# A change to a kernel

A Trainium2 kernel in Tile. Each change is traced through the code before it is run; then its result is given, and at the end why.

## The inputs

From the reference program:

~~~python
D_MODEL = 2048
BATCH = 1
SEQ = 256
DEPTH = 1
CTX_LEN = 256
GRID_W = 64
ATTN_HEADS = 8
ATTN_HEAD_DIM = 64
ATTN_VALUE_DIM = 2 * ATTN_HEAD_DIM
ATTN_WIDTH = ATTN_HEADS * ATTN_VALUE_DIM
QK_WIDTH = 2 * ATTN_HEADS * ATTN_HEAD_DIM
ROPE_THETA = 10000.0
Q_BLOCK = 128
POOL_WINDOWS = (2, 4, 8, 16)
POOL_GROUPS = len(POOL_WINDOWS)
POOL_WIDTH = D_MODEL // 2
POOL_GROUP_DIM = POOL_WIDTH // POOL_GROUPS
N_BRANCHES = 2
D_FF = 4 * D_MODEL
EPS = 1e-6
Q_OFF = 0
K_OFF = Q_OFF + QK_WIDTH
V_OFF = K_OFF + QK_WIDTH
P_OFF = V_OFF + ATTN_WIDTH
G_OFF = P_OFF + POOL_WIDTH
IN_WIDTH = G_OFF + N_BRANCHES * D_MODEL
kernel_name = "hybrid_diffattn_pool_dit_layer"
_drawn_inputs = setup_inputs
def setup_inputs(seed: int = 0) -> dict:
    key = jax.random.key(seed)
    ks = jax.random.split(key, 24)
    f32 = jnp.float32
    def nrm(k, shape, scale):
        return jax.random.normal(k, shape, f32) * scale
    return {
        "x": nrm(ks[0], (BATCH, SEQ, D_MODEL), 1.0),
        "c": nrm(ks[1], (BATCH, D_MODEL), 1.0),
        "ctx": nrm(ks[2], (BATCH, CTX_LEN, D_MODEL), 1.0),
        "c_ctx": nrm(ks[3], (D_MODEL,), 1.0),
        "w_mod": nrm(ks[4], (DEPTH, D_MODEL, 6 * D_MODEL), D_MODEL ** -0.5),
        "b_mod": nrm(ks[5], (DEPTH, 6 * D_MODEL), 0.02),
        "norm_attn_w": 1.0 + nrm(ks[6], (DEPTH, D_MODEL), 0.1),
        "w_in": nrm(ks[7], (DEPTH, D_MODEL, IN_WIDTH), D_MODEL ** -0.5),
        "q_norm_w": 1.0 + nrm(ks[8], (DEPTH, ATTN_HEAD_DIM), 0.1),
        "k_norm_w": 1.0 + nrm(ks[9], (DEPTH, ATTN_HEAD_DIM), 0.1),
        "lambda_q1": nrm(ks[10], (DEPTH, ATTN_HEAD_DIM), 0.1),
        "lambda_k1": nrm(ks[11], (DEPTH, ATTN_HEAD_DIM), 0.1),
        "lambda_q2": nrm(ks[12], (DEPTH, ATTN_HEAD_DIM), 0.1),
        "lambda_k2": nrm(ks[13], (DEPTH, ATTN_HEAD_DIM), 0.1),
        "subln_w": 1.0 + nrm(ks[14], (DEPTH, ATTN_VALUE_DIM), 0.1),
        "pool_w": nrm(ks[15], (DEPTH, POOL_GROUPS, POOL_GROUP_DIM, POOL_GROUP_DIM), POOL_GROUP_DIM ** -0.5),
        "pool_scale": 1.0 + nrm(ks[16], (DEPTH, POOL_WIDTH), 0.1),
        "w_a_up": nrm(ks[17], (DEPTH, ATTN_WIDTH, D_MODEL), ATTN_WIDTH ** -0.5),
        "w_b_up": nrm(ks[18], (DEPTH, POOL_WIDTH, D_MODEL), POOL_WIDTH ** -0.5),
        "w_o": nrm(ks[19], (DEPTH, D_MODEL, D_MODEL), D_MODEL ** -0.5),
        "norm_mlp_w": 1.0 + nrm(ks[20], (DEPTH, D_MODEL), 0.1),
        "w_ff1": nrm(ks[21], (DEPTH, D_MODEL, D_FF), D_MODEL ** -0.5),
        "w_ff2": nrm(ks[22], (DEPTH, D_FF, D_MODEL), D_FF ** -0.5),
    }
def setup_inputs(seed=0):
    import zlib
    import numpy as np
    out = dict(_drawn_inputs(seed))
    spreads = {}
    factors = {'q_norm_w': 4.508,
     'k_norm_w': 3.719,
     'lambda_q1': 200.0,
     'lambda_q2': 158.096,
     'lambda_k2': 8.0}
    for name, (base, spread) in spreads.items():
        noise = np.random.default_rng([zlib.crc32(name.encode()), seed]).standard_normal(out[name].shape)
        drawn = base * np.exp(spread * noise) if base else spread * noise
        out[name] = __import__('jax').numpy.asarray(drawn.astype(out[name].dtype))
    for name, factor in factors.items():
        out[name] = (out[name] * factor).astype(out[name].dtype)
    return out
~~~

## The kernel

This version passes the check below.

~~~python
import math
from functools import partial
from contextlib import ExitStack
import numpy as np
import concourse.bass as bass
import concourse.tile as tile
from concourse import mybir
from concourse._compat import with_exitstack
F32 = mybir.dt.float32
F32R = mybir.dt.float32r
AF = mybir.ActivationFunctionType
ALU = mybir.AluOpType
AX = mybir.AxisListType
P = 128
D = 2048
KT = D // P
T = 256
NH = 8
EPS = 1e-6
LAM0 = 0.8 - 0.6 * math.exp(0.0)
SQ_MAX = 3.39e38
SUM_MAX = 3.385e38
EVERY = 4.4
WINDOWS = (2, 4, 8, 16)
PRM = {}
_o = 0
for _n, _w in (("ident", 128), ("c", 16), ("cc", 16), ("bca", 16), ("bsa", 16), ("nw", 16),
               ("pscale", 8), ("subln", 1), ("edge", 60), ("quads", 2)):
    PRM[_n] = (_o, _o + _w)
    _o += _w
PRM_W = _o
PRQ = {}
_o = 0
for _n, _w in (("cos", 128), ("sin", 128), ("wq", 64), ("wk", 64), ("lq1", 64), ("lk1", 64),
               ("lq2", 64), ("lk2", 64)):
    PRQ[_n] = (_o, _o + _w)
    _o += _w
PRQ_W = _o
@with_exitstack
def layer(ctx: ExitStack, tc, a, out):
    nc = tc.nc
    pool = ctx.enter_context(tc.tile_pool(name="sb", bufs=1))
    psum = ctx.enter_context(tc.tile_pool(name="ps", bufs=8, space=bass.MemoryType.PSUM))
    pe, gp = nc.tensor, nc.gpsimd
    pin = tc.keep_in_program_order
    ordered = [False]
    ordered_pe = [False]
    class Engine:
        def __init__(self, engine, flag):
            self.engine = engine
            self.flag = flag
        def __getattr__(self, name):
            emit = getattr(self.engine, name)
            return (lambda *a, **k: pin(emit(*a, **k))) if self.flag[0] else emit
    act, vec, pe, sp = Engine(nc.scalar, ordered), Engine(nc.vector, ordered), Engine(nc.tensor, ordered_pe), nc.sync
    def bank(name):
        return psum.tile([P, 512], F32, tag="ps", name=name)
    def work(name, shape=None, dt=F32):
        return pool.tile(shape or [P, 512], dt, tag="w2", name=name, bufs=9)
    def s16(name, shape, dt=F32):
        return pool.tile(shape, dt, tag="s16", name=name, bufs=7)
    def s8(name, shape, dt=F32):
        return pool.tile(shape, dt, tag="s8", name=name, bufs=2)
    def small(name, n):
        return pool.tile([P, 16], F32, tag="sm", name=name, bufs=12)[:, 0:n]
    def pairtile(name):
        return s16(name, [P, 2, 8, T], F32R)
    late = [None]
    credit = [0.0]
    credit_rate = [0.0]
    waiting = []
    def later(n, fn):
        waiting.append([n, fn])
    def tick():
        for w in waiting:
            w[0] -= 1
        while waiting:
            due = [w for w in waiting if w[0] <= 0]
            if not due:
                break
            waiting.remove(due[0])
            due[0][1]()
    def flush():
        while waiting:
            waiting.pop(0)[1]()
    def raw_chunk(src, n=1024):
        raw = pool.tile([P, n], F32, tag="raw", name="raw", bufs=5)
        sp.dma_start(raw, src)
        return raw
    def chain(*gens):
        for g in gens:
            yield from g
    stream = []
    def plan(name, *idx, rate=0.0):
        stream.append(((name,) + idx, rate))
    for f in range(KT):
        for i in range(4):
            plan("w_m", f, i)
            if (f, i) == (9, 0):
                plan("prq")
        if f % 2 == 0:
            plan("w_k", 0, f // 2)
            plan("w_q", 0, f // 2)
        if f == 1:
            for i in range(4):
                plan("cT", i)
    for n, g, rate in (("w_v", 0, 1.5), ("w_q", 1, 1.0), ("w_k", 1, 1.5), ("w_v", 1, 1.5)):
        for ch in range(8):
            plan(n, g, ch, rate=rate)
    for g in range(4):
        for i in range(4):
            plan("w_p", 2 * g + i // 2, i % 2, rate=1.0)
            if g > 1 and i == 1:
                plan("pool_w", g - 2)
    for g in range(4):
        for n, nk in (("w_gb_in", 8), ("w_b", 4), ("w_ga_in", 8), ("w_a", 4)):
            for ch in range(nk):
                plan(n, g, ch, rate=0.42)
                if g == 0 and n == "w_gb_in" and ch in (1, 7):
                    plan("pool_w", 2 if ch == 1 else 3)
    for g in range(4):
        for ch in range(8):
            plan("w_o", g, ch, rate=0.25 if g < 3 else 0.0)
            if g == 0:
                plan("x", ch // 4, ch % 4)
    for b in range(9):
        if b == 0:
            for k in range(KT):
                plan("w_ff1a", k, rate=0.25 if k > 3 else 0.0)
        elif b < 8:
            for i in range(16):
                plan("w_ff1", 8 * b - 8 + i // 2, i % 2, rate=0.25)
        for g in range(4 if b > 0 else 0):
            for ch in range(4):
                plan("w_ff2", b - 1, g, ch, rate=0.25)
    AHEAD = 2
    FIRST_AHEAD = 3
    x1s = []
    first = []
    def x1_tile():
        if not x1s:
            x1s.append(s16("x1", [P, 2, D]))
        return x1s[0]
    loaded = []
    done = [0]
    wide = [None]
    def mod_raw(f, i):
        if f % 2 == 0:
            return pool.tile([P, 1024], F32, tag="raw", name="raw", bufs=5)
        if i > 1:
            return pool.tile([P, 1024], F32, tag="aT", name="raw", bufs=2)
        if i == 0:
            wide[0] = s8("raw", [P, 2, 1024])
        return wide[0][:, i, :]
    def load_next():
        key, rate = stream[len(loaded)]
        src = a[key[0]]
        for i in key[1:]:
            src = src[i]
        if key[0] == "prq":
            nc.sync.dma_start(prq, src)
            loaded.append((key, None, None))
            return
        if key[0] in ("cT", "x"):
            dst = cT[:, 4 * key[1]:4 * key[1] + 4, :] if key[0] == "cT" else x1_tile()[:, key[1], key[2] * 512:key[2] * 512 + 512]
            nc.sync.dma_start(dst, src)
            loaded.append((key, None, None))
            return
        n = src.shape[-1]
        if key[0] == "w_m":
            raw = mod_raw(*key[1:])
            sp.dma_start(raw, src)
            loaded.append((key, raw, raw))
            return
        raw = raw_chunk(src, n)
        if key == ("w_ff1a", 0):
            hi, lo = (pool.tile([P, n], F32R, tag="aT", name=nm, bufs=2) for nm in ("hi0", "lo0"))
        elif key == ("w_ff1a", 1):
            halves = [[work(nm, dt=F32R) for nm in ("hi1", "lo1")] for _ in range(2)]
            for h in range(2):
                split(*halves[h], raw[:, h * 512:h * 512 + 512])
            loaded.append((key, *zip(*halves)))
            return
        elif key[:2] == ("w_k", 0):
            if not first:
                first.append(s16("first", [P, 4, 1024], F32R))
            i = 2 * (key[2] % 2)
            hi, lo = first[0][:, i, :], first[0][:, i + 1, :]
        else:
            hi = pool.tile([P, n], F32R, tag="whi", name="whi", bufs=3)
            lo = pool.tile([P, n], F32R, tag="wlo", name="wlo", bufs=3)
        act.copy(hi, raw)
        vec.tensor_sub(lo, raw, hi.bitcast(F32))
        loaded.append((key, hi, lo))
        credit[0] += rate
        credit_rate[0] = rate
        while credit[0] >= 1.0:
            credit[0] -= 1.0
            if late[0] is not None:
                next(late[0], None)
    def wchunk(*key, ahead=AHEAD):
        while len(loaded) < min(done[0] + 1 + ahead, len(stream)) or loaded[done[0]][1] is None:
            if loaded and done[0] < len(loaded) and loaded[done[0]][1] is None:
                done[0] += 1
                continue
            load_next()
        got, hi, lo = loaded[done[0]]
        assert got == key, (got, key)
        loaded[done[0]] = None
        done[0] += 1
        tick()
        return hi, lo
    def split(hi, lo, src):
        act.copy(hi, src)
        vec.tensor_sub(lo, src, hi.bitcast(F32))
    def mm3(o, l_hi, l_lo, r_hi, r_lo, start, stop):
        pe.matmul(o, l_hi, r_hi, start=start, stop=False)
        pe.matmul(o, l_hi, r_lo, start=False, stop=False)
        pe.matmul(o, l_lo, r_hi, start=False, stop=stop)
    def rsq(v, n, div, tag=None):
        mk = (lambda nm: small(nm, n)) if n <= 16 else (lambda nm: work(nm, [P, n]))
        y = mk(tag or "rq_y")
        pin(act.activation(y, v, AF.Ln, scale=div * 2.0 ** -64, bias=epsb))
        act.activation(y, y, AF.Exp, scale=-0.5, bias=ebias)
        t = mk("rq_t")
        vec.scalar_tensor_tensor(t, y, -0.5 * div, y, ALU.mult, ALU.mult)
        vec.scalar_tensor_tensor(t, v, EPS / div, t, ALU.add, ALU.mult)
        vec.scalar_tensor_tensor(y, t, 1.5, y, ALU.add, ALU.mult)
        return y
    prm = pool.tile([P, PRM_W], F32, tag="prm", name="prm")
    prq = s8("prq", [P, PRQ_W])
    nc.sync.dma_start(prm, a["prm"])
    xT = s16("xT", [P, KT, T])
    cT = s16("cT", [P, KT, T])
    for i in range(4):
        nc.sync.dma_start(xT[:, 4 * i:4 * i + 4, :], a["xT"][i])
    def pr(name):
        lo, hi = PRM[name]
        return prm[:, lo:hi]
    def pq(name):
        lo, hi = PRQ[name]
        return prq[:, lo:hi]
    ident = pr("ident")
    ones = pool.tile([P, P], F32R, tag="ones", name="ones")
    vec.memset(ones.bitcast(F32), 1.0)
    ebias = pool.tile([P, 1], F32, tag="ebias", name="ebias")
    vec.memset(ebias, -32.0 * math.log(2.0))
    epsb = pool.tile([P, 1], F32, tag="epsb", name="epsb")
    vec.memset(epsb, EPS * 2.0 ** -64)
    mean = pool.tile([P, P], F32, tag="mean", name="mean")
    vec.memset(mean, 1.0 / P)
    sg = work("sg", [P, 32])
    act.activation(sg, prm[:, PRM["c"][0]:PRM["cc"][1]], AF.Sigmoid)
    tc.keep_in_program_order(act.preload_act_table_set("natural_log_exp_and_others"))
    sil = pool.tile([P, 2, KT], F32, tag="sil", name="sil")
    vec.tensor_mul(sil.rearrange("p a k -> p (a k)"), sg, prm[:, PRM["c"][0]:PRM["cc"][1]])
    cv = work("cv", [P, KT, 32])
    vec.memset(cv, 0.0)
    vec.tensor_copy(cv[:, :, 0:2], sil.rearrange("p a k -> p k a"))
    quads = pr("quads")
    vec.tensor_scalar(pr("bca"), pr("bca"), 1.0, None, ALU.add)
    bias2 = prm[:, PRM["bca"][0]:PRM["bsa"][1]].rearrange("p (a k) -> p a k", a=2)
    tabs = pool.tile([P, 4, 2, 64], F32, tag="tabs", name="tabs")
    wkt = pool.tile([P, 64], F32, tag="wkt", name="wkt")
    nlam = pool.tile([P, 1], F32, tag="nlam", name="nlam")
    sub8 = pool.tile([P, 1], F32, tag="sub8", name="sub8")
    vec.tensor_scalar(sub8, pr("subln"), 1.0 - LAM0, None, ALU.mult)
    def tables():
        vec.tensor_copy(wkt, pq("wk"))
        vec.tensor_scalar(pq("wq"), pq("wq"), 0.125, None, ALU.mult)
        for i, w in enumerate(("wq", "wk")):
            wv = pq(w)
            for t in range(2):
                vec.tensor_mul(tabs[:, 2 * i, t, :], pq("cos")[:, t * 64:t * 64 + 64], wv)
                so = tabs[:, 2 * i + 1, t, :].rearrange("p (a b f) -> p a b f", a=2, b=2)
                si = pq("sin")[:, t * 64:t * 64 + 64].rearrange("p (a b f) -> p a b f", a=2, b=2)
                wr = wv.rearrange("p (a b f) -> p a b f", a=2, b=2)
                for b in range(2):
                    vec.tensor_mul(so[:, :, b, :], si[:, :, b, :], wr[:, :, 1 - b, :])
        lm = work("lm", [P, 2, 64])
        lam2 = small("lam2", 2)
        for i in range(2):
            vec.tensor_mul(lm[:, i, :], pq(f"lq{i + 1}"), pq(f"lk{i + 1}"))
        vec.reduce_sum(lam2, lm, axis=AX.X)
        act.activation(lam2, lam2, AF.Exp)
        vec.tensor_sub(nlam, lam2[:, 1:2], lam2[:, 0:1])
        vec.tensor_scalar(nlam, nlam, -LAM0, None, ALU.add)
    hL = [pairtile(f"hL{i}") for i in range(2)]
    hC = [pairtile(f"hC{i}") for i in range(2)]
    def act_slice(tiles, k, part):
        return tiles[k // 8][:, part, k % 8, :]
    def both(tiles, k):
        return tiles[k // 8][:, :, k % 8, :]
    def tok(tiles, k, part, t):
        return tiles[k // 8][:, part, k % 8, t * P:t * P + P]
    def mod_tile(f, ps):
        raws = [wchunk("w_m", f, i, ahead=FIRST_AHEAD)[0] for i in range(4)]
        c = (f % 2) * T
        for i in range(4):
            for j in range(4):
                k = 4 * i + j
                pe.matmul(ps[32 * j:32 * j + 32, c:c + T], cv[:, k, :], raws[i][:, j * T:j * T + T],
                          start=k < 4, stop=k >= 12)
        rows = work("rows", [P, T])
        act.copy(rows, ps[:, c:c + T])
        return rows
    def mod_columns(f, rows):
        pt = bank("modT")
        for a in range(2):
            pe.matmul(pt[:, 2 * a:2 * a + 2], rows[:, a * P:a * P + P], quads, start=a == 0, stop=a == 1,
                      skip_group_check=True)
        col = small("col", 4)
        act.copy(col, pt[:, 0:4])
        c3 = col.rearrange("p (a c) -> p a c", a=2)
        vec.tensor_add(c3, c3, bias2[:, :, f:f + 1].broadcast_to([P, 2, 2]))
        vec.tensor_scalar(c3[:, 0, :], c3[:, 0, :], pr("nw")[:, f:f + 1], None, ALU.mult)
        return c3
    def hidden(f, t, c3):
        src, h = ((xT, hL), (cT, hC))[t]
        u = work("hw", [P, T])
        ht, k8 = h[f // 8], f % 8
        bias = c3[:, 1, t:t + 1]
        vec.scalar_tensor_tensor(u, src[:, f, :], c3[:, 0, t:t + 1], rms[t], ALU.mult, ALU.mult)
        act.activation(ht[:, 0, k8, :], u, AF.Identity, bias=bias)
        vec.scalar_tensor_tensor(ht[:, 1, k8, :], u, bias, ht[:, 0, k8, :].bitcast(F32), ALU.add, ALU.subtract)
    def tokens(nt):
        return [(hL, 0), (hL, 1), (hC, 0), (hC, 1)][:nt]
    def xmm(banks, toks, k, hi, lo, sl, first, last):
        for ps, (h, t) in zip(banks, toks):
            mm3(ps, tok(h, k, 0, t), tok(h, k, 1, t), hi[:, sl], lo[:, sl], first, last)
    def xstat(w, banks, toks, nk=8, last=1, more=0):
        for ch in range(nk - last + 1):
            n = last if ch == nk - last else 1
            chunks = [wchunk(*w, ch + i, ahead=max(AHEAD - i, more if i == last - 1 else 0)) for i in range(n)]
            order = [(i, kk, t) for i in range(n) for kk in range(2) for t in range(len(banks))]
            if ch == nk - last:
                order.sort(key=lambda o: o[2])
            groups = [order] if n == 1 else [[o for o in order if o[2] == t] for t in range(len(banks))]
            for group in groups:
                for part in range(2):
                    for i, kk, t in group:
                        k = 2 * (ch + i) + kk
                        h, tt = toks[t]
                        wt = chunks[i][part][:, kk * 512:kk * 512 + 512]
                        if part == 0:
                            pe.matmul(banks[t], tok(h, k, 0, tt), wt, start=k == 0, stop=False)
                            pe.matmul(banks[t], tok(h, k, 1, tt), wt, start=False, stop=False)
                        else:
                            pe.matmul(banks[t], tok(h, k, 0, tt), wt, start=False, stop=k == 2 * nk - 1)
            yield len(banks)
    turned = [0, 0]
    def qk_evac(ps, tt, g, dest, tab, wait):
        raw = work("qraw")
        act.copy(raw, ps)
        sq = work("qsq")
        act.activation(sq, ps, AF.Square)
        ss = small("qss", 8)
        vec.reduce_sum(ss, sq.rearrange("p (h d) -> p h d", d=64), axis=AX.X)
        r = rsq(ss, 8, 1.0 / 64)
        r3 = raw.rearrange("p (h d) -> p h d", d=64)
        vec.tensor_mul(r3, r3, r.unsqueeze(2).broadcast_to([P, 8, 64]))
        if tt < 2:
            sq3 = sq.rearrange("p (h d) -> p h d", d=64)
            for ax in range(2):
                for b in range(2):
                    o = ax * 32 + b * 16
                    i = ax * 32 + (1 - b) * 16
                    vec.tensor_mul(sq3[:, :, o:o + 16], r3[:, :, i:i + 16],
                                   tabs[:, tab + 1, tt, o:o + 16].unsqueeze(1).broadcast_to([P, 8, 16]))
            vec.tensor_mul(r3, r3, tabs[:, tab, tt, :].unsqueeze(1).broadcast_to([P, 8, 64]))
            gp.tensor_add(raw, raw, sq)
        else:
            vec.tensor_mul(r3, r3, wkt.unsqueeze(1).broadcast_to([P, 8, 64]))
        def turn():
            pt = bank("qkT")
            for i in range(4):
                pin(pe.transpose(pt[:, i * P:i * P + P], raw[:, i * P:i * P + P], ident))
            act.copy(dest[:, 4 * g:4 * g + 4, tt * P:tt * P + P], pt.rearrange("p (i t) -> p i t", t=P))
            turned[g] += 1
        later(wait, turn)
    def square_sums(src, eng, sb, i):
        sq = [work("sq") for _ in range(2)]
        for h in range(2):
            k = 4 * i + 2 * h
            xs = src[:, k:k + 2, :].rearrange("p a t -> p (a t)")
            act.activation(sq[h], xs, AF.Square)
        eng.tensor_add(sq[0], sq[0], sq[1])
        return lambda: [pin(pe.matmul(sb[:, 0:T], mean, sq[0][:, h * T:h * T + T], start=(i + h == 0), stop=(i + h == 4)))
                        for h in range(2)]
    fb = {}
    held = {}
    def products(n, k):
        w = "w_q" if n == "q" else "w_k"
        if w not in fb:
            fb[w] = [bank(f"{w}_{t}") for t in range(4 if n != "q" else 2)]
        hi, lo = held[w, k // 2]
        c = (k % 2) * 512
        for t in range(2):
            t4 = t + (2 if n == "kc" else 0)
            xmm([fb[w][t4]], [tokens(4)[t4]], k, hi, lo, slice(c, c + 512), k == 0, k == KT - 1)
    cols = {}
    total = []
    def context_squares(i):
        sq = [work("sq") for _ in range(2)]
        for h in range(2):
            act.activation(sq[h], cT[:, 4 * i + 2 * h:4 * i + 2 * h + 2, :].rearrange("p a t -> p (a t)"), AF.Square)
        vec.tensor_add(sq[0], sq[0], sq[1])
        if total:
            vec.tensor_add(total[0], total[0], sq[0])
        else:
            total.append(sq[0])
    def modulate(f, rows):
        cols[f] = mod_columns(f, rows)
        hidden(f, 0, cols[f])
        if f > 2:
            hidden(f, 1, cols[f])
    ordered_pe[0] = True
    sb = bank("ssq")
    for i in range(4):
        square_sums(xT, vec, sb, i)()
    rms = [rsq(sb[:, 0:T], T, P / D, "rms")]
    for f in range(KT):
        if f % 2 == 0:
            ps = bank("mod")
        rows = mod_tile(f, ps)
        if f % 2 == 0:
            for w in ("w_k", "w_q"):
                held[w, f // 2] = wchunk(w, 0, f // 2, ahead=FIRST_AHEAD)
        if f == 0:
            modulate(f, rows)
            products("kx", 0)
            products("q", 0)
        elif f == 1:
            modulate(f, rows)
            products("kx", 1)
            products("q", 1)
        elif f == 2:
            for i in range(4):
                context_squares(i)
            sq = total[0]
            vec.tensor_add(sq[:, 0:T], sq[:, 0:T], sq[:, T:2 * T])
            modulate(f, rows)
            sb = bank("ssq")
            pe.matmul(sb[:, 0:T], mean, sq[:, 0:T], start=True, stop=True)
            rms.append(rsq(sb[:, 0:T], T, P / D, "rms"))
            for k in range(3):
                hidden(k, 1, cols[k])
            products("kc", 0)
            products("kc", 1)
        else:
            products("kx", f - 1)
            modulate(f, rows)
            products("q", f - 1)
            products("kc", f - 1)
        if f == 10:
            tables()
    for n in ("kx", "q", "kc"):
        products(n, KT - 1)
    ordered_pe[0] = False
    kb, qb = fb["w_k"], fb["w_q"]
    qT = s8("qT", [P, NH, T])
    kT = s16("kT", [P, NH, 2 * T])
    for t in range(4):
        qk_evac(kb[t], t, 0, kT, 2, 3 + t)
    for t in range(2):
        qk_evac(qb[t], t, 0, qT, 0, 6 + t)
    ga_bc = s8("ga_bc", [P, D])
    mods = {}
    parts = []
    def late_gen():
        for name in ("ga", "cm", "sm", "gm"):
            if name == "ga":
                dst = ga_bc
            elif name == "gm":
                mods["gm"] = s8("gm_bc", [P, D])
                dst = mods["gm"]
            else:
                if "sb" not in mods:
                    mods["sb"] = s16("sb", [P, 2, D])
                dst = mods["sb"][:, 0 if name == "cm" else 1, :]
            for half in range(2):
                yield
                for part in parts:
                    if part in waiting:
                        waiting.remove(part)
                        part[1]()
                acc = pool.tile([P, 1024], F32, tag="macc", name="macc", bufs=1)
                gp.memset(acc, 0.0)
                nc.gpsimd.dma_start(acc[0:1, :], a["b_" + name][half])
                norm_w = []
                for k in range(KT):
                    raw = raw_chunk(a["w_" + name][half, k])
                    if name == "cm" and k == 8:
                        for q in range(2):
                            norm_w.append(work("nmw"))
                            nc.gpsimd.dma_start(norm_w[q], a["nmw"][2 * half + q])
                    later(2 if credit_rate[0] < 1 else 1, partial(late_part, acc, raw, k))
                    parts.append(waiting[-1])
                    if k == KT - 1:
                        o = dst[:, half * 1024:half * 1024 + 1024]
                        later(2 if credit_rate[0] < 1 else 1, partial(late_split, acc, norm_w, o))
                        parts.append(waiting[-1])
                    yield
    def late_part(acc, raw, k):
        pin(vec.scalar_tensor_tensor(acc, raw, sil[:, 0, k:k + 1], acc, ALU.mult, ALU.add))
    def late_split(acc, norm_w, o):
        for q in range(2):
            part = partial(late_half, q, acc, norm_w, o)
            if q == 0:
                part()
            else:
                later(2, part)
                parts.append(waiting[-1])
    def late_half(q, acc, norm_w, o):
        ah, al = work("ah", dt=F32R), work("al", dt=F32R)
        split(ah, al, acc[:, q * 512:q * 512 + 512])
        later(3, partial(late_sum, ah, al, norm_w[q] if norm_w else None, o[:, q * 512:q * 512 + 512]))
    def late_sum(ah, al, wr, o):
        ps = bank("late")
        pin(pe.matmul(ps, ones, ah, start=True, stop=False))
        pe.matmul(ps, ones, al, start=False, stop=True)
        if wr is not None:
            vec.scalar_tensor_tensor(o, ps, 1.0, wr, ALU.add, ALU.mult)
        else:
            act.copy(o, ps)
    late[0] = late_gen()
    v = s16("v", [P, 4, 1024])
    values = [0]
    def v_group(g):
        bs = [bank(f"v{g}_{t}") for t in range(4)]
        for ch, w in enumerate(xstat(("w_v", g), bs, tokens(4))):
            yield w if g == 0 or ch > 1 else 2 * ch
        for t in range(4):
            act.copy(v[:, t, g * 512:g * 512 + 512], bs[t])
        values[0] += 4
    def k_group(g):
        bs = [bank(f"k{g}_{t}") for t in range(4)]
        for ch, w in enumerate(xstat(("w_k", g), bs, tokens(4))):
            if ch < 7:
                yield w
        for t in range(4):
            qk_evac(bs[t], t, g, kT, 2, 3 + t)
        yield w
    def q_group(g):
        bs = [bank(f"q{g}_{t}") for t in range(2)]
        for _ in xstat(("w_q", g), bs, tokens(2)):
            yield 0
        for t in range(2):
            qk_evac(bs[t], t, g, qT, 0, 4 + t)
    oT = pairtile("oT")
    heads = [0]
    aTs = {}
    ob = {}
    def scores(h, qt):
        pp, mx, sm = [], small("mx", 2), small("sm2", 2)
        bs = []
        for p in range(2):
            ps = bank("sc")
            sl = slice(64 * p, 64 * p + 64)
            pe.matmul(ps, qT[sl, h, qt * P:qt * P + P], kT[sl, h, :], start=True, stop=True)
            vec.reduce_max(mx[:, p:p + 1], ps, axis=AX.X, negate=True)
            bs.append(ps)
        for p in range(2):
            e = work("e")
            act.activation(e, bs[p], AF.Exp, bias=mx[:, p:p + 1], accum_out=sm[:, p:p + 1])
            pp.append(e)
        r = small("rs", 2)
        vec.reciprocal(r, sm)
        vec.tensor_mul(r[:, 1:2], r[:, 1:2], nlam)
        act.activation(pp[1], pp[1], AF.Copy, scale=r[:, 1:2])
        vec.scalar_tensor_tensor(pp[0], pp[0], r[:, 0:1], pp[1], ALU.mult, ALU.add)
        return pp[0]
    def a_transpose(h, qt, at):
        if qt == 0:
            aTs[h] = pool.tile([P, 4, T], F32, tag="aT", name="aT", bufs=2)
        pt = bank("aTp")
        for i in range(4):
            pin(pe.transpose(pt[:, i * P:i * P + P], at[:, i * P:i * P + P], ident))
        act.copy(aTs[h][:, :, qt * P:qt * P + P], pt.rearrange("p (i t) -> p i t", t=P))
    def av(h):
        assert h < values[0]
        if h % 2 == 0:
            ob[h // 2] = bank("ob")
        ps = ob[h // 2]
        for kc in range(4):
            pe.matmul(ps[:, (h % 2) * T:(h % 2) * T + T], v[:, kc, h * P:h * P + P], aTs[h][:, kc, :],
                      start=(kc == 0), stop=(kc == 3))
        if h % 2 == 1:
            osb = work("osb")
            act.copy(osb, ps)
            sq = work("osq")
            act.activation(sq, ps, AF.Square)
            gp.tensor_scalar(sq, sq, SQ_MAX, None, ALU.min)
            def norm():
                sp = bank("osum")
                pin(pe.matmul(sp, mean, sq, start=True, stop=True))
                r = rsq(sp, 512, 1.0)
                vec.scalar_tensor_tensor(r, sp, SUM_MAX / P, r, ALU.is_lt, ALU.mult)
                vec.scalar_tensor_tensor(osb, osb, sub8, r, ALU.mult, ALU.mult)
                o2 = osb.rearrange("p (a t) -> p a t", t=T)
                split(oT[:, 0, h - 1:h + 1, :], oT[:, 1, h - 1:h + 1, :], o2)
                heads[0] += 2
            later(5, norm)
    def attention(h0, h1):
        units = [(h, qt) for h in range(h0, h1) for qt in range(2)]
        behind = []
        for u in units + [None, None]:
            while u and turned[u[0] // 4] < 6 or len(behind) == 2 and behind[0][1] == 1 and values[0] < behind[0][0]:
                yield
            if u:
                behind.append((*u, scores(*u)))
            if len(behind) > 2 or not u:
                h, qt, at = behind.pop(0)
                a_transpose(h, qt, at)
                if qt == 1 and h > h0:
                    av(h - 1)
            yield
        av(h1 - 1)
        yield
    ybh = [None]
    diff = []
    def pooling():
        yb = pairtile("yb")
        ybh[0] = yb
        diff.clear()
        for g, w in enumerate(WINDOWS):
            ps = bank("pin")
            for i in range(2):
                for kc in range(2):
                    hi, lo = wchunk("w_p", 2 * g + i, kc)
                    for kk in range(8):
                        k = 8 * kc + kk
                        sl = slice(kk * P, kk * P + P)
                        mm3(ps[:, i * T:i * T + T], hi[:, sl], lo[:, sl], act_slice(hL, k, 0), act_slice(hL, k, 1),
                            k == 0, k == KT - 1)
                    if g > 1 and i == 0 and kc == 1:
                        pool_out(g - 2)
                    yield 2
            s0 = 8 - w // 2
            sums = []
            for i in range(2):
                src, oth = work("za", [P, T + 16]), work("zb", [P, T + 16])
                gp.memset(src[:, 0:8], 0.0)
                gp.memset(src[:, T + 8:T + 16], 0.0)
                act.copy(src[:, 8:T + 8], ps[:, i * T:i * T + T])
                step, n = 1, T + 16
                while step < w:
                    n -= step
                    gp.tensor_add(oth[:, 0:n], src[:, 0:n], src[:, step:step + n])
                    src, oth = oth, src
                    step *= 2
                sums.append(src[:, s0:s0 + T])
            later(3 if g < 3 else 6, partial(pool_diff, g, w, ps, sums))
    def pool_diff(g, w, ps, sums):
        d = work("d")
        n0, n1 = w // 2, w // 2 - 1
        e0 = PRM["edge"][0] + sum(x - 1 for x in WINDOWS[:g]) * 2
        for i, s in enumerate(sums):
            pin(vec.tensor_mul(s[:, 0:n0], s[:, 0:n0], prm[:, e0:e0 + n0]))
            if n1:
                vec.tensor_mul(s[:, T - n1:T], s[:, T - n1:T], prm[:, e0 + n0:e0 + n0 + n1])
            sl = slice(i * T, i * T + T)
            vec.scalar_tensor_tensor(d[:, sl], s, 1.0 / w, ps[:, sl], ALU.mult, ALU.subtract)
        diff.append((work("dh", dt=F32R), work("dl", dt=F32R)))
        later(1, partial(split, *diff[-1], d))
    def pool_out(g):
        dh, dl = diff[g]
        wh, wl = wchunk("pool_w", g)
        pd = bank("pd")
        for i in range(2):
            for k in range(2):
                sl = slice(k * T + i * P, k * T + i * P + P)
                mm3(pd[:, i * T:i * T + T], wh[:, sl], wl[:, sl], dh[:, k * T:k * T + T],
                    dl[:, k * T:k * T + T], k == 0, k == 1)
        y = work("py", [P, 2, T])
        for i in range(2):
            act.activation(y[:, i, :], pd[:, i * T:i * T + T], AF.Copy, scale=pr("pscale")[:, 2 * g + i:2 * g + i + 1])
        split(ybh[0][:, 0, 2 * g:2 * g + 2, :], ybh[0][:, 1, 2 * g:2 * g + 2, :], y)
    mix = []
    def gates():
        for g in range(4):
            if g % 2 == 0:
                mix.append(pairtile(f"mix{g // 2}"))
            part = []
            for gname, wname in (("w_gb_in", "w_b"), ("w_ga_in", "w_a")):
                pg = [bank(f"pg{t}") for t in range(2)]
                for ch, w in enumerate(xstat((gname, g), pg, tokens(2))):
                    if g == 0 and gname == "w_gb_in" and ch == 1:
                        pool_out(2)
                    yield w
                sgm = [work("sgm") for _ in range(2)]
                for t in range(2):
                    act.activation(sgm[t], pg[t], AF.Sigmoid)
                if g == 0 and gname == "w_gb_in":
                    pool_out(3)
                if wname == "w_a":
                    assert heads[0] == NH
                src = [oT] if wname == "w_a" else [ybh[0]]
                py = [bank(f"pyy{t}") for t in range(2)]
                yield from xstat((wname, g), py, [(src, 0), (src, 1)], nk=4)
                for t in range(2):
                    vec.tensor_mul(sgm[t], sgm[t], py[t])
                part.append(sgm)
            for t in range(2):
                vec.tensor_add(part[0][t], part[0][t], part[1][t])
            later(4, partial(mix_turn, g, part[0]))
    def mix_turn(g, part):
        turn4(mix[g // 2], 4 * (g % 2), part)
    def turn4(m, k8, part):
        for i in range(2):
            pt = bank("turnT")
            for t in range(2):
                for kk in range(2):
                    f = (2 * i + kk) * P
                    pin(pe.transpose(pt[:, kk * T + t * P:kk * T + t * P + P], part[t][:, f:f + P], ident))
            k = k8 + 2 * i
            split(m[:, 0, k:k + 2, :], m[:, 1, k:k + 2, :], pt.rearrange("p (a t) -> p a t", t=T))
    def run(bulk, side, every):
        n = -every
        for w in bulk:
            n += w
            while n >= every:
                n -= every
                next(side, None)
    run(v_group(0), iter(()), 1)
    run(chain(q_group(1), k_group(1), v_group(1), pooling(), gates()), attention(0, 8), EVERY)
    tc.keep_in_program_order(act.preload_act_table_set("natural_log_exp_and_others"))
    x1 = x1_tile()
    ssq = small("ssq8", 8)
    yt = s16("yt", [P, 2, D])
    def scaled(g):
        gs = slice(g * 512, g * 512 + 512)
        for t in range(2):
            vec.tensor_mul(yt[:, t, gs], x1[:, t, gs], mods["sb"][:, 0, gs])
    def projected(g, t, ps):
        gs = slice(g * 512, g * 512 + 512)
        tmp = work("xtmp")
        vec.tensor_mul(tmp, ps, ga_bc[:, gs])
        vec.tensor_add(x1[:, t, gs], tmp, x1[:, t, gs])
        sq = work("x1sq")
        act.activation(sq, x1[:, t, gs], AF.Square, accum_out=ssq[:, 4 * t + g:4 * t + g + 1])
    r2 = {}
    def norm2(t):
        rv = small("rv", 1)
        vec.reduce_sum(rv, ssq[:, 4 * t:4 * t + 4], axis=AX.X)
        r2[t] = rsq(rv, 1, 1.0 / D)
    for g in range(4):
        bs = [bank(f"wo{t}") for t in range(2)]
        for ch, _ in enumerate(xstat(("w_o", g), bs, [(mix, 0), (mix, 1)], last=3 if g == 3 else 1, more=2 if g == 3 else 0)):
            ordered_pe[0] = g == 3 and ch == 4
        if g < 3:
            for t in range(2):
                projected(g, t, bs[t])
            scaled(g)
    while "gm" not in mods:
        next(late[0])
    flush()
    h2 = [pairtile(f"h2_{i}") for i in range(2)]
    def shifted(kp, ts=(0, 1)):
        fs = slice(kp * T, kp * T + T)
        for t in ts:
            vec.scalar_tensor_tensor(yt[:, t, fs], yt[:, t, fs], r2[t], mods["sb"][:, 1, fs], ALU.mult, ALU.add)
    def hidden2(kp, ts=(0, 1)):
        pt = bank("h2T")
        for t in ts:
            for kk in range(2):
                pe.transpose(pt[:, kk * T + t * P:kk * T + t * P + P],
                             yt[:, t, kp * T + kk * P:kp * T + kk * P + P], ident)
        k8 = (2 * kp) % 8
        ht = h2[kp // 4]
        sl = slice(ts[0] * P, ts[-1] * P + P)
        split(ht[:, 0, k8:k8 + 2, sl], ht[:, 1, k8:k8 + 2, sl], pt.rearrange("p (a t) -> p a t", t=T)[:, :, sl])
    acc = s16("acc", [P, 2, D])
    acts = {}
    def ff1_first(wo):
        ordered[0] = True
        bs = [[bank(f"f1_{t}{h}") for h in range(2)] for t in range(2)]
        chunks = {}
        def products(k, t):
            hi, lo = chunks[k]
            for h in range(2):
                whi, wlo = (w[h] if isinstance(w, tuple) else w[:, h * 512:h * 512 + 512] for w in (hi, lo))
                mm3(bs[t][h], tok(h2, k, 0, t), tok(h2, k, 1, t), whi, wlo, k == 0, k == KT - 1)
        projected(3, 0, wo[0])
        norm2(0)
        shifted(0, (0,))
        hidden2(0, (0,))
        chunks[0] = wchunk("w_ff1a", 0, ahead=1)
        products(0, 0)
        projected(3, 1, wo[1])
        shifted(1, (0,))
        hidden2(1, (0,))
        chunks[1] = wchunk("w_ff1a", 1, ahead=1)
        products(1, 0)
        norm2(1)
        shifted(0, (1,))
        chunks[2] = wchunk("w_ff1a", 2, ahead=0)
        products(2, 0)
        hidden2(0, (1,))
        products(0, 1)
        shifted(1, (1,))
        hidden2(1, (1,))
        products(1, 1)
        ordered[0] = ordered_pe[0] = False
        scaled(3)
        shifted(2)
        hidden2(2)
        products(2, 1)
        for k in range(3, KT):
            if k % 2 == 0 and k < 14:
                shifted(k // 2 + 1)
                hidden2(k // 2 + 1)
            chunks[k] = wchunk("w_ff1a", k)
            for t in range(2):
                products(k, t)
        at = pairtile("act")
        acts[0] = at
        for h in range(2):
            part = []
            for t in range(2):
                r = work("relu")
                act.activation(r, bs[t][h], AF.Relu)
                gp.tensor_mul(r, r, r)
                part.append(r)
            later(3 + h, partial(turn4, at, 4 * h, part))
    def ff1(b):
        at = pairtile("act")
        acts[b] = at
        for i in range(4):
            s = work("f1s")
            for j in range(2):
                f = 8 * b - 8 + 2 * i + j
                ps = bank("f1")
                for kc in range(2):
                    hi, lo = wchunk("w_ff1", f, kc)
                    for kk in range(8):
                        k = 8 * kc + kk
                        pe.matmul(ps, hi[:, kk * P:kk * P + P], both(h2, k), start=k == 0, stop=False)
                    for kk in range(8):
                        k = 8 * kc + kk
                        pe.matmul(ps[:, T:2 * T], lo[:, kk * P:kk * P + P], act_slice(h2, k, 0), start=False,
                                  stop=k == KT - 1)
                c = work("f1c", [P, T])
                act.copy(c, ps[:, T:2 * T])
                vec.tensor_add(s[:, j * T:j * T + T], ps[:, 0:T], c)
            sq = work("rsq2")
            r = work("relu")
            act.activation(r, s, AF.Relu)
            gp.tensor_mul(sq, r, r)
            split(at[:, 0, 2 * i:2 * i + 2, :], at[:, 1, 2 * i:2 * i + 2, :], sq.rearrange("p (a t) -> p a t", t=T))
    def ff2(b):
        at = [acts[b]]
        for g in range(4):
            bs = [bank(f"f2_{t}") for t in range(2)]
            for _ in xstat(("w_ff2", b, g), bs, [(at, 0), (at, 1)], nk=4, last=2 if b == 7 and g == 3 else 1):
                pass
            gs = slice(g * 512, g * 512 + 512)
            for t in range(2):
                if b == 0:
                    act.copy(acc[:, t, gs], bs[t])
                elif b < 7:
                    vec.tensor_add(acc[:, t, gs], bs[t], acc[:, t, gs])
                else:
                    n = 256 if g == 3 else 512
                    for c in range(0, 512, n):
                        o = work("o", [P, n])
                        cs = slice(g * 512 + c, g * 512 + c + n)
                        vec.tensor_mul(o, bs[t][:, c:c + n], mods["gm"][:, cs])
                        vec.tensor_add(o, o, acc[:, t, cs])
                        nc.sync.dma_start(out[t * P:t * P + P, cs], o)
    ff1_first(bs)
    for b in range(8):
        if b < 7:
            ff1(b + 1)
        else:
            for g in range(4):
                gs = slice(g * 512, g * 512 + 512)
                for t in range(2):
                    gp.tensor_mul(acc[:, t, gs], acc[:, t, gs], mods["gm"][:, gs])
                    gp.tensor_add(acc[:, t, gs], acc[:, t, gs], x1[:, t, gs])
        ff2(b)
def _xs(w):
    k, n = w.shape
    return w.reshape(k // 256, 2, P, n // 512, 512).transpose(3, 0, 2, 1, 4).reshape(n // 512, k // 256, P, 1024)
def _ws(w):
    k, n = w.shape
    return w.reshape(k // 1024, 8, P, n // P, P).transpose(3, 0, 2, 1, 4).reshape(n // P, k // 1024, P, 1024)
def _ko(w):
    k, n = w.shape
    return w.reshape(k // P, P, n // 1024, 1024).transpose(2, 0, 1, 3)
def _cols(v):
    return v.reshape(-1, P).T
def _layout(inp):
    f = {k: np.asarray(v) for k, v in inp.items()}
    m = {}
    def put(name, arr):
        m[name] = np.ascontiguousarray(arr)
    for n, s in (("xT", "x"), ("cT", "ctx")):
        put(n, f[s][0].T.reshape(4, 4, P, T).transpose(0, 2, 1, 3))
    put("x", f["x"][0].reshape(2, P, 4, 512).transpose(0, 2, 1, 3))
    wm, bm = f["w_mod"][0], f["b_mod"][0]
    chunk = {n: slice(i * D, (i + 1) * D) for i, n in enumerate(("sa", "ca", "ga", "sm", "cm", "gm"))}
    both = np.stack([wm[:, chunk[n]].reshape(4, 4, P, KT, 128) for n in ("ca", "sa")], 4)
    put("w_m", both.transpose(3, 0, 2, 1, 4, 5).reshape(KT, 4, P, 1024))
    for n in ("ga", "cm", "sm", "gm"):
        put("w_" + n, _ko(wm[:, chunk[n]]))
        put("b_" + n, bm[chunk[n]].reshape(2, 1, 1024))
    put("nmw", np.broadcast_to(f["norm_mlp_w"][0].reshape(4, 1, 512), (4, P, 512)))
    wi = f["w_in"][0]
    put("w_q", _xs(wi[:, 0:1024]))
    put("w_k", _xs(wi[:, 1024:2048]))
    put("w_v", _xs(wi[:, 2048:3072]))
    put("w_p", _ws(wi[:, 3072:4096]))
    put("w_ga_in", _xs(wi[:, 4096:6144]))
    put("w_gb_in", _xs(wi[:, 6144:8192]))
    put("pool_w", f["pool_w"][0].reshape(4, 2, P, T).transpose(0, 2, 1, 3).reshape(4, P, 512))
    put("w_a", _xs(f["w_a_up"][0]))
    put("w_b", _xs(f["w_b_up"][0]))
    put("w_o", _xs(f["w_o"][0]))
    put("w_ff1a", _ko(f["w_ff1"][0][:, :1024])[0])
    put("w_ff1", _ws(f["w_ff1"][0][:, 1024:]))
    w2 = f["w_ff2"][0].reshape(8, 1024, D)
    put("w_ff2", np.stack([_xs(w2[b]) for b in range(8)]))
    edge = []
    t = np.arange(T)
    for w in WINDOWS:
        cnt = np.clip(t + w // 2, 0, T) - np.clip(t - w // 2, 0, T)
        e = np.float32(w) / cnt.astype(np.float32)
        ee = np.concatenate([e[:w // 2], e[T - (w // 2 - 1):] if w > 2 else e[:0]])
        edge.append(np.concatenate([ee, np.zeros(2 * (w - 1) - len(ee), np.float32)]))
    edge = np.concatenate(edge)
    pc = {"ident": np.eye(P, dtype=np.float32), "c": _cols(f["c"][0]), "cc": _cols(f["c_ctx"]),
          "bsa": _cols(bm[chunk["sa"]]), "bca": _cols(bm[chunk["ca"]]), "nw": _cols(f["norm_attn_w"][0]),
          "pscale": _cols(f["pool_scale"][0]), "subln": f["subln_w"][0][:, None],
          "edge": np.broadcast_to(edge, (P, len(edge))), "quads": np.tile(np.eye(32, 2, dtype=np.float32), (4, 1))}
    prm = np.zeros((P, PRM_W), np.float32)
    for n, v in pc.items():
        lo = PRM[n][0]
        prm[:, lo:lo + v.shape[1]] = v
    m["prm"] = prm
    inv = (np.float32(10000.0) ** (-np.arange(0, 32, 2, dtype=np.float32) / np.float32(32))).astype(np.float32)
    row = (t // 64).astype(np.float32)[:, None] * inv[None]
    col = (t % 64).astype(np.float32)[:, None] * inv[None]
    cos = np.concatenate([np.cos(row), np.cos(row), np.cos(col), np.cos(col)], 1)
    sin = np.concatenate([-np.sin(row), np.sin(row), -np.sin(col), np.sin(col)], 1)
    pc = {"cos": cos.reshape(2, P, 64).transpose(1, 0, 2).reshape(P, 128),
          "sin": sin.reshape(2, P, 64).transpose(1, 0, 2).reshape(P, 128),
          "wq": f["q_norm_w"], "wk": f["k_norm_w"], "lq1": f["lambda_q1"], "lk1": f["lambda_k1"],
          "lq2": f["lambda_q2"], "lk2": f["lambda_k2"]}
    prq = np.zeros((P, PRQ_W), np.float32)
    for n, v in pc.items():
        lo, hi = PRQ[n]
        prq[:, lo:hi] = np.broadcast_to(v, (P, hi - lo))
    m["prq"] = prq
    return m
def kernel(**inputs):
    import concourse.bacc as bacc
    from concourse.bass_utils import run_bass_kernel_spmd
    arrays = _layout(inputs)
    nc = bacc.Bacc("TRN2", target_bir_lowering=False, num_devices=1)
    aps = {n: nc.dram_tensor(f"in_{n}_dram", v.shape, mybir.dt.from_np(v.dtype), kind="ExternalInput").ap()
           for n, v in arrays.items()}
    out = nc.dram_tensor("out_0_dram", (T, D), F32, kind="ExternalOutput").ap()
    with tile.TileContext(nc) as tc:
        layer(tc, aps, out)
    r = run_bass_kernel_spmd(nc, [{f"in_{n}_dram": v for n, v in arrays.items()}], core_ids=[0])
    return r.results[0]["out_0_dram"].reshape(1, T, D)
~~~

## The check

Each version is built for the chip and then run in the instruction-level simulator with its race detector on. The run must end, and the outputs must be finite and agree with the reference within bounds. A version can fail by a data race, a semaphore race, a deadlock, NaN or inf, wrong values, a read of memory that it has not written, or a refusal by the build. The simulator fills memory that was never written with NaN and refuses most reads of bytes that still belong to an earlier tile. Tile gives a tile its slot at its first write; tiles of one tag take their slots in the order in which the code first writes them, while other ready work may be reordered; a deadlock over slots is found when the kernel is built.

## Change 1, to the kernel above

~~~diff
--- before.py
+++ after.py
@@ -172,7 +172,12 @@
             sp.dma_start(raw, src)
             loaded.append((key, raw, raw))
             return
-        raw = raw_chunk(src, n)
+        if key[:2] in (("w_k", 0), ("w_q", 0)):
+            tag = "whi" if key[0] == "w_k" else "wlo"
+            raw = pool.tile([P, n], F32, tag=tag, name="raw", bufs=3)
+            sp.dma_start(raw, src)
+        else:
+            raw = raw_chunk(src, n)
         if key == ("w_ff1a", 0):
             hi, lo = (pool.tile([P, n], F32R, tag="aT", name=nm, bufs=2) for nm in ("hi0", "lo0"))
         elif key == ("w_ff1a", 1):
@@ -429,16 +434,16 @@
         if f == 0:
             modulate(f, rows)
             products("kx", 0)
+        elif f == 1:
             products("q", 0)
-        elif f == 1:
             modulate(f, rows)
-            products("kx", 1)
-            products("q", 1)
-        elif f == 2:
             for i in range(4):
                 context_squares(i)
             sq = total[0]
             vec.tensor_add(sq[:, 0:T], sq[:, 0:T], sq[:, T:2 * T])
+            products("kx", 1)
+        elif f == 2:
+            products("q", 1)
             modulate(f, rows)
             sb = bank("ssq")
             pe.matmul(sb[:, 0:T], mean, sq[:, 0:T], start=True, stop=True)
~~~

### Trace

1. Hunks, in order.
 - `load_next`: group 0 of `w_k` and `w_q` takes its raw tile from tag `whi` (for `w_k`) or `wlo` (for `w_q`), 3 buffers each, instead of `raw`.
 - Loop `f == 0`: `products("q", 0)` leaves.
 - Loop `f == 1`: now `products("q", 0)`, `modulate`, the four `context_squares(i)`, the add over `sq`, and `products("kx", 1)`.
 - Loop `f == 2`: starts with `products("q", 1)`. The squares of `cT` (tag `s16`) are gone from here; the `mean` matmul stays.

2. Is there room in `whi`? Its first writes run K0raw, Q0hi, K1raw, Q1hi, K2raw and so on, since the `w_k` halves live in `first`. A raw ends at its `vec.tensor_sub`. In the middle, pair 3 loads during `mod_tile(6)`, while Q2hi waits for `products("q", 5)` later in f=6. Live then are Q2hi, K3raw and Q3hi, which is three. For `wlo` they are Q2lo, Q3raw and Q3lo, also three. The count fits.

3. Last trips: `wchunk("w_m", 15, 3, ahead=3)` loads V0, V1 and V2. Q7hi, V0hi and V1hi fill the tag, so V2hi waits for `products("q", 15)` after the loop. Those matmuls need only Q7 and `hL`, and nothing ahead of them needs V2hi. K7raw and Q7raw are already released by their splits. No cycle.

4. Type and size: an F32 `[P, 1024]` tile occupies 4096 bytes per partition, as the F32R one does. `hi` is still written as F32R by `act.copy`, so the matmul operands keep their rounded producer. Tag `raw` loses users, so its pressure drops.

5. Are the weights of the moved products present? `held["w_k", 0]` and `held["w_q", 0]` are set at f=0. `products("q", 0)` at f=1 reads `hL` slice 0, written by `hidden(0, 0, ...)` at f=0. `products("kx", 1)` and `products("q", 1)` follow `modulate(1)`. Each group still runs k = 0, 1, 2 in order, and `start` falls on k == 0 in its own bank. This closes.

6. Banks at the early trips: `fb["w_k"]` takes four tiles and `fb["w_q"]` two, with first writes spread over f=0 to f=2. With `mod` and one of `modT` or `ssq`, that is eight. The kc banks are first written at f=2, after `ssq`; `modT` is released by `act.copy(col, ...)` and `ssq` by `rsq`. Nothing here has to wait for a later instruction.

7. Does `cT` hold its data when `context_squares` runs at f=1? Only `load_next` writes it, under the key `cT`. Stream indices: `w_m` f=0 is 0..3, K0 is 4, Q0 is 5, `w_m` f=1 is 6..9, `cT` 0..3 is 10..13, and `w_m` f=2 begins at 14.

8. `wchunk` loads while `len(loaded) < done[0] + 1 + ahead`. The last call in `mod_tile(1)` is for `w_m` (1, 3), so `done` = 9 and the bound is 9 + 1 + 3 = 13. Indices 0..12 are then loaded, which covers `cT` 0, 1 and 2. The second condition looks at `loaded[9][1]`, a raw tile and not None, so it adds nothing. Index 13, the load of `cT[:, 12:16, :]`, has not been issued.

9. Does another call in f=1 load it? The `w_k`/`w_q` fetches sit under `if f % 2 == 0`. `products` reads `held`. `modulate(1)` calls `hidden(f, 0, ...)` alone and never `wchunk`. The next call is `wchunk("w_m", 2, 0)`, in the next trip.

10. `context_squares(3)` therefore emits `act.activation(sq[h], cT[:, 12:14, :]...)` and the same for `cT[:, 14:16, :]` before the writing DMA exists in the code. Dependencies follow code order, so the later DMA becomes a write after this read and is held behind it. No schedule can put the data there first.

11. What do those bytes hold? `cT` is among the first seven `s16` tiles (`xT`, `cT`, `hL`, `hC`, `first`), so its slot has no earlier tile. The bytes were never written and the simulator fills them with NaN. The squares would go through `total[0]` into `rms[1]` and all context rows.

12. Before the change the same calls stood in f=2, after `mod_tile(2)`. Its first `wchunk` (done = 10) steps over the None entries to index 14 and so loads index 13. The move removed that cover.

13. Weighing: the slot reuse in `whi` and `wlo` closes by count. The read of the last quarter of `cT` is certain on every schedule and comes early. NaN is its consequence; the first fault is the read of never-written memory. The forecast is a failure of that kind.

Verdict before the run: it reads memory that it has not written, or goes out of bounds (chance of passing: 3 in 100).

### Result

The version read memory that it had not written, or went out of bounds.

~~~text
RuntimeError: Attempt to read data for sbuf tensor cT_65 (id: 9) accessed memory that's uninitialized
~~~

## Trying a fix

Steps 8 to 10 found this fault. The tensor `cT_65` of the message is the tile `cT`; its columns 12 to 15 belong to stream index 13, while thirteen entries are loaded. A repair must issue that load before `context_squares(3)`; one `load_next()` keeps the squares at f=1.

~~~diff
--- before.py
+++ after.py
@@ -438,4 +438,5 @@
             products("q", 0)
             modulate(f, rows)
+            load_next()
             for i in range(4):
                 context_squares(i)
~~~

After `mod_tile(1)` exactly indices 0 to 12 are loaded, so the added call takes index 13, the last quarter of `cT`. It needs no raw tile, and its slot is already held. The squares then wait for that DMA. In tag `w2`, `cv`, `rms[0]`, the total and a new pair make five of nine. The early banks reach eight and no more. The remaining risk is an order among moved products that the first fault hid. Chance of passing: 90 in 100.

The patched version passed the check.

The pass confirms that the missing load of index 13 was the fault; the patched version was not run on a chip. The patch cures it and keeps every part of the change. It gives up only generality: the bare `load_next()` relies on thirteen entries being loaded at that point. Leaving `context_squares(3)` and the add over `sq` for `f == 2` is another place to mend, untried.

## Why change 1 failed

The deciding rule is that Tile derives dependencies from the order of accesses in the code: a read emitted before its only writer gets no dependency on it. Before the change, the first `wchunk` of `mod_tile(2)` issued the last `cT` load ahead of these reads. A chip would be harmed: the squares would take whatever bytes lay in SBUF and spoil `rms[1]` (not run).

The trace in hindsight. The forecast was right. Step 8 decided it, with the bound 9 + 1 + 3 = 13; steps 9 to 12 closed the way out through another `wchunk` and named the lost cover. One detail of step 3 is wrong and changes nothing: `wchunk("w_m", 15, 3, ahead=3)` issues only V2, because V0 and V1 were already issued by the calls for `w_m` (15, 1) and (15, 2); all three are still issued by the end of `mod_tile(15)`. The patched version keeps the raw tiles in `whi` and `wlo` and the moved products, so its pass bears out the conclusions of steps 2, 3, 5 and 6 for the check.

To carry over. When a consumer moves earlier in a kernel whose loads are emitted by a look-ahead stream, compute the stream index of its last load and compare it with the look-ahead bound at the last fetch before the new place.
